# A change to a kernel

A Trainium2 kernel in Tile. Each change is traced through the code before it is run; then its result is given, and at the end why.

## The inputs

From the reference program:

~~~python
D_MODEL = 1024
BATCH = 1
SEQ = 128
DEPTH = 2
DEC_BATCH = 1
DEC_SEQ = 256
PAST_LEN = 128
GRID_W = 64
N_DIR = 2
D_MIX = D_MODEL
GROUP_W = D_MIX // 4
HEAD_DIM = 64
N_HEADS_G = GROUP_W // HEAD_DIM
D_FF = 4 * D_MODEL
MOD_CH = 6
NORM_EPS = 1e-6
LB_FLOOR = 1e-30
RW_LORA_W = 16
RW_LORA_A = 16
RW_LORA_G = 32
RW_GN_EPS = 64e-5
RW_COLS = 3 * GROUP_W + N_DIR * RW_LORA_W + N_DIR * RW_LORA_A + RW_LORA_G
RW_SPLITS = [GROUP_W, 2 * GROUP_W, 3 * GROUP_W, 3 * GROUP_W + N_DIR * RW_LORA_W,
             3 * GROUP_W + N_DIR * RW_LORA_W + N_DIR * RW_LORA_A]
HG_CHUNK = 16
HG_COLS = 5 * GROUP_W
SSD_GROUPS = 2
SSD_STATE = 128
SSD_CHUNK = 64
SS_CONV_CH = GROUP_W + 2 * SSD_GROUPS * SSD_STATE
SS_COLS = GROUP_W + SS_CONV_CH + N_DIR * N_HEADS_G
LRU_C = 8.0
LR_COLS = 2 * GROUP_W
CONV_W = 4
CONV_PAD_L = 2
CONV_PAD_R = 1
P_IN = RW_COLS + HG_COLS + SS_COLS + LR_COLS
kernel_name = 'hybrid_bidir_recurrent_diffusion_step'
_first_inputs = setup_inputs
~~~

The reference program's inputs, by name, type and shape:

~~~text
x_prompt: float32 [1, 128, 1024]
x_sample: float32 [1, 256, 1024]
state_rwkv: float32 [1, 2, 2, 4, 64, 64]
state_hgrn: float32 [1, 2, 2, 4, 64, 64]
state_ssd: float32 [1, 2, 2, 4, 64, 128]
state_lru: float32 [1, 2, 2, 256]
c: float32 [1, 1024]
c_ctx: float32 [1024]
mod_w: float32 [2, 1024, 6144]
mod_b: float32 [2, 6144]
norm_g: float32 [2, 4, 1024]
w_in: float32 [2, 1024, 3688]
w_out: float32 [2, 1024, 1024]
rw_mu: float32 [2, 864]
rw_w0: float32 [2, 2, 256]
rw_w2: float32 [2, 2, 16, 256]
rw_a0: float32 [2, 2, 256]
rw_a2: float32 [2, 2, 16, 256]
rw_g2: float32 [2, 32, 256]
rw_kk: float32 [2, 256]
rw_ka: float32 [2, 256]
rw_rk: float32 [2, 4, 64]
rw_ln_w: float32 [2, 256]
rw_ln_b: float32 [2, 256]
hg_lb: float32 [2, 2, 256]
hg_norm: float32 [2, 256]
ss_conv_w: float32 [2, 4, 768]
ss_conv_b: float32 [2, 768]
ss_dt_bias: float32 [2, 2, 4]
ss_A_log: float32 [2, 2, 4]
ss_D: float32 [2, 4]
ss_norm: float32 [2, 256]
lr_conv_w: float32 [2, 4, 256]
lr_conv_b: float32 [2, 256]
lr_wa: float32 [2, 2, 4, 64, 64]
lr_ba: float32 [2, 2, 256]
lr_wx: float32 [2, 2, 4, 64, 64]
lr_bx: float32 [2, 2, 256]
lr_lam: float32 [2, 2, 256]
mlp_w1: float32 [2, 1024, 4096]
mlp_w2: float32 [2, 4096, 1024]
~~~

## The kernel

This version passes the check below. Parts that the changes do not touch are left out, as marked.

~~~python
import math
from contextlib import ExitStack, contextmanager
import numpy as np
import concourse.bass as bass
import concourse.tile as tile
from concourse import mybir
from concourse._compat import with_exitstack
F32 = mybir.dt.float32
F32R = mybir.dt.float32r
I32 = mybir.dt.int32
AF = mybir.ActivationFunctionType
OP = mybir.AluOpType
AX = mybir.AxisListType
PSUM = bass.MemoryType.PSUM
L = 2
D = 1024
NCTX, NLAT, NT = 128, 256, 384
KT = D // 128
NFF = 32
EPS = 1e-6
GN_EPS = 64e-5
DECAY = math.exp(-0.5)
GELU_C = math.sqrt(2.0 / math.pi)
GAP = 386
NSTASH, HELD, MW = 7, 3, 3
RIGHT = ("hgrn", "ssd", "lru")
ROUND, URGENT, MODS, PSTEP, FIRST = 3000, 24, 0.4, 4, 4
ORD = 9
EARLY, BESIDE = (((0, 1), (0, 2), (1, 0)), ()), (((1, 1), (1, 2)), ())
FRESH = 2
CONV = tuple(range(17, 23)) + (25, 26)
TOK = (0, 130, 258)
LEVELS = (1, 2, 4, 8, 16, 32)
RW0, HG0, SS0, LR0 = 0, 864, 2144, 3176
def _tile_columns():
    r = lambda a, n=128: list(range(a, a + n))
    t = [r(RW0 + 768, 96) + r(SS0 + 1024, 8)]
    t += [r(RW0 + 256), r(RW0 + 384), r(RW0), r(RW0 + 128), r(RW0 + 512), r(RW0 + 640)]
    for p in range(2):
        for part in (2, 3, 0, 1, 4):
            t.append(r(HG0 + part * 256 + p * 128))
    t += [r(SS0 + 256 + 128 * i) for i in range(6)] + [r(SS0 + 128 * i) for i in range(2)]
    t += [r(LR0 + 256 + 128 * i) for i in range(2)] + [r(LR0 + 128 * i) for i in range(2)]
    return t
COLS = _tile_columns()
NTILE = len(COLS)
GROUPS = ("rwkv", "hgrn", "ssd", "lru")
T_HG, T_SS, T_LR = 7, 17, 25
_r = sum((list(range(*{"hgrn": (T_HG, T_SS), "ssd": (T_SS, T_LR), "lru": (T_LR, NTILE)}[k])) for k in RIGHT), [])
ORDER = [0, 1, 3, 5] + _r[:ORD] + [2, 4, 6] + _r[ORD:]
# ... lines 51 to 55 left out
    same = hp == hj
# ... lines 57 to 78 left out
CONST = _constants()
COFF = {}
# ... lines 81 to 84 left out
NCONST = _o
POFF = {}
# ... lines 87 to 92 left out
NPAR = _o
def layout(i):
# ... lines 95 to 117 left out
    for g, nm in enumerate(("lr_wa", "lr_wx")):
# ... lines 119 to 123 left out
    par = np.zeros((L, 128, NPAR), np.float32)
    def put(nm, v):
        off, n = POFF[nm]
        par[:, :, off:off + n] = v
# ... lines 128 to 135 left out
    for nm, src in (("w0", "rw_w0"), ("a0", "rw_a0"), ("kk", "rw_kk"), ("ka", "rw_ka"), ("rk", "rw_rk"),
                    ("lnw", "rw_ln_w"), ("lnb", "rw_ln_b"), ("hgn", "hg_norm"), ("ssn", "ss_norm"),
                    ("scb", "ss_conv_b"), ("lcb", "lr_conv_b"), ("ba", "lr_ba"), ("bx", "lr_bx"),
                    ("lam", "lr_lam"), ("lb", "hg_lb")):
# ... lines 140 to 154 left out
OUTS = {"yp": (NCTX, D), "ys": (NLAT, D), "n_rw": (128, L, 2, 2, 64), "n_hg": (128, L, 2, 2, 64),
        "n_ss": (128, L, 2, 256), "n_lr": (128, L, 2, 2)}
def returned(r):
    rw = r["n_rw"].reshape(2, 64, L, 2, 2, 64).transpose(2, 3, 4, 0, 5, 1).reshape(1, L, 2, 4, 64, 64)
    hg = r["n_hg"].reshape(2, 64, L, 2, 2, 64).transpose(2, 3, 4, 0, 1, 5).reshape(1, L, 2, 4, 64, 64)
    ss = r["n_ss"].transpose(1, 2, 3, 0).reshape(1, L, 2, 4, 64, 128)
    lr = r["n_lr"].transpose(1, 2, 3, 0).reshape(1, L, 2, 256)
    return (r["yp"].reshape(1, NCTX, D), r["ys"].reshape(1, NLAT, D),
            *(np.ascontiguousarray(v) for v in (rw, hg, ss, lr)))
def finished(flow):
    try:
        while True:
            next(flow)
    except StopIteration as e:
        return e.value
class Tensor:
    def __init__(self, tc):
        self.tc, self.engine, self.last = tc, tc.nc.tensor, None
        self.ordered, self.ns = False, 0.0
    def put(self, ins, left, right):
        size = lambda v: math.prod(v.shape[1:])
        if left.dtype == F32R:
            self.ns += 13 + size(right) / 2.4
        elif size(left) == 32:
            self.ns += 250
        elif left.shape[0] == 64:
            self.ns += size(right) * 0.92
        else:
            self.ns += max(224, size(right) * 2.2)
        if self.ordered:
            if self.last is not None:
                self.tc.add_manual_dep(ins.ins, self.last.name, mybir.DependencyInfo(
                    mybir.DependencyClass.NoSync, mybir.DependencyReason.DATA), reason="order of the trace")
            self.last = ins.ins
        return ins
    def matmul(self, out, left, right, **k):
        return self.put(self.engine.matmul(out, left, right, **k), left, right)
    def transpose(self, out, left, right):
        return self.put(self.engine.transpose(out, left, right), left, right)
class Trunk:
    def __init__(self, ctx, tc, a, o):
        self.ctx, self.tc, self.nc, self.a, self.o = ctx, tc, tc.nc, a, o
        nc = tc.nc
        self.T, self.V, self.S, self.G = Tensor(tc), nc.vector, nc.scalar, nc.gpsimd
        pool = lambda name, **k: ctx.enter_context(tc.tile_pool(name=name, **k))
        self.keep = pool("keep", bufs=1)
        self.lay = pool("lay", bufs=1)
        self.wts = pool("wts", bufs=2)
# ... lines 203 to 205 left out
        self.ps = pool("ps", bufs=2, space=PSUM)
        self.n = 0
    def name(self, s):
        self.n += 1
        return f"{s}_{self.n}"
    BANKS = {"pj": 2, "md": 1, "r0": 1, "r1": 1, "r2": 1, "h": 2}
    def bank(self, tag=None):
        if tag is None:
            tag = self.ring[0]
            self.ring.append(self.ring.pop(0))
        return self.ps.tile([128, 512], F32, tag=tag, bufs=self.BANKS[tag], name=self.name(tag))
    def small(self, n, tag, dt=F32, bufs=None):
        k = {} if bufs is None else {"bufs": bufs}
        return self.tiny.tile([128, n], dt, tag=tag, name=self.name(tag), **k)
    def c(self, nm):
        o, n = COFF[nm]
        return self.cst[:, o:o + n]
    def p(self, nm, i=None, n=1):
        o, w = POFF[nm]
        if i is None:
            return self.par[self.l][:, o:o + w]
        return self.par[self.l][:, o + i:o + i + n]
    def rsqrt(self, m, n, tag):
        V = self.V
# ... lines 230 to 233 left out
        V.tensor_scalar(b, m.bitcast(I32), 1, None, op0=OP.logical_shift_right)
        V.tensor_scalar(y.bitcast(I32), b, -1.0, float(0x5F3759DF), op0=OP.mult, op1=OP.add)
        V.tensor_scalar(mh, m, -0.5, None, op0=OP.mult)
        for _ in range(3):
# ... lines 238 to 244 left out
    def start(self):
        nc, a = self.nc, self.a
        self.cst = self.keep.tile([128, NCONST], F32, name="cst")
        nc.sync.dma_start(self.c("ident"), a["cst"][:, 0:128])
        self.par = [self.keep.tile([128, NPAR], F32, name=f"par{l}") for l in range(L)]
        self.csil = self.keep.tile([128, KT, 32], F32, name="csil")
        cond = self.lay.tile([128, KT, 32], F32, tag="row", name="cond")
        nc.sync.dma_start(cond, a["cond"])
        self.home = [a["xp"], a["xs"][0:128], a["xs"][128:256]]
        sg = self.lay.tile([128, KT, 32], F32, tag="mb", name="condsg")
        self.S.activation(sg, cond, AF.Sigmoid)
        self.V.tensor_mul(self.csil, cond, sg)
        self.onec = self.c("ones")[:, 0:1]
        self.pick = self.keep.tile([128, 16], F32R, name="pick")
        h = self.begin()
        self.reset = self.keep.tile([128, NT], F32, name="reset")
        self.G.memset(self.reset, 1.0)
        self.G.memset(self.reset.rearrange("p (c t) -> p c t", t=64)[:, :, 0], 0.0)
        return h
    def begin(self):
        nc, a, V, T = self.nc, self.a, self.V, self.T
        h = self.split_buffers()
        scale, sh = (self.lay.tile([128, KT, 2], F32, tag=t, name=self.name(t)) for t in ("scale", "sh"))
        W, nk = D // 2, KT // 2
        with self.tc.tile_pool(name="first", bufs=1) as pool, self.tc.tile_pool(name=self.name("np"), bufs=2) as self.np:
            ws, mbs, xs = [], [], []
            for f in range(2):
                for k in range(KT):
                    w = pool.tile([128, 2, W], F32, tag=f"w{f}_{k}", name=self.name("w"))
                    src = a["mod_w"][0, k * 128:k * 128 + 128, W * f:]
                    nc.sync.dma_start(w, bass.AP(tensor=src.tensor, offset=src.offset, ap=[[6 * D, 128], [D, 2], [1, W]]))
                    ws.append(w)
                    if f == 0 and k == 0:
                        for l in range(L):
                            nc.sync.dma_start(self.par[l], a["par"][l])
                    if f == 0 and k % 2 and k < 7:
                        t = k // 2
                        x = pool.tile([128, D], F32, tag=f"x{t}", name=self.name("x"))
                        nc.sync.dma_start(x, self.home[t])
                        xs.append(x)
                    if k == 5:
                        mb = self.np.tile([64, W], F32, tag="mb", name=self.name("mb"))
                        src = a["mod_b"][0]
                        nc.sync.dma_start(mb, bass.AP(tensor=src.tensor, offset=src.offset + W * f,
                                                      ap=[[D, 2], [0, 32], [1, W]]))
                        mbs.append(mb)
            banks = {t: [self.bank(b) for b in bs] for t, bs in enumerate((("r0", "r1"), ("r2", "h"), ("h", "md")))}
            self.parameters()
            for t in range(3):
                self.turn_over(xs[t], banks[t])
            for f in range(2):
                ps = self.bank("pj")
                for k in range(KT):
                    for i in range(2):
                        T.matmul(ps[32 * i:32 * i + 32, :W], self.csil[:, k, :], ws[f * KT + k][:, i, :],
                                 start=k == 0, stop=k == KT - 1)
                row = self.np.tile([64, W], F32, tag="row", name=self.name("row"))
                V.tensor_add(row, ps[0:64, :W], mbs[f])
                pt = self.bank("pj")
                for q in range(nk):
                    T.transpose(pt[:, q * 64:q * 64 + 64], row[:, q * 128:q * 128 + 128], self.c("ident")[0:64, 0:64])
                v = pt[:, 0:64 * nk].rearrange("p (q i r) -> p q i r", q=nk, i=2)
                ks = slice(nk * f, nk * f + nk)
                self.S.activation(sh[:, ks, :], v[:, :, 0, 0:2], AF.Copy)
                off = POFF["g1"][0] + nk * f
                V.scalar_tensor_tensor(scale[:, ks, :], v[:, :, 1, 0:2], 1.0,
                                       self.par[0][:, off:off + nk, None].to_broadcast([128, nk, 2]), op0=OP.add, op1=OP.mult)
                for t in range(3):
                    self.modulate(t, ks, banks[t], *h, scale, sh)
        return h
    def state(self, nm, sh):
        t = self.mp.tile([128] + sh, F32, tag=nm, name=self.name(nm))
        self.nc.sync.dma_start(t, self.a[nm][:, self.l])
        return t
    def unit(self, src, pool=None, bufs=2):
        raw = self.wts.tile([128, 1024], F32, tag="raw", name=self.name("raw"), bufs=2)
        self.nc.sync.dma_start(raw, src)
        return self.split_tile(pool or self.wts, "w", raw, 1024, bufs)
    def prepare(self, srcs):
        self.fresh = [self.unit(src, self.ahead, FRESH) for src in srcs]
    def rows_steps(self, w, h, last=None):
        ps = self.bank("pj")
        (whi, wlo), (hhi, hlo) = w, h
        steps = [(w, x, k) for k in range(KT) for w, x in ((whi, hhi), (whi, hlo), (wlo, hhi))]
        cuts = [lambda v: v]
        if last is not None:
            others = slice(0, 3, 2) if last == 1 else slice(0, 2)
            cuts = [lambda v, s=s: v.rearrange("p (t c) -> p t c", t=3)[:, s, :] for s in (others, slice(last, last + 1))]
        for cut in cuts:
            out = cut(ps[:, :NT])
            for i, (w, x, k) in enumerate(steps):
                self.T.matmul(out, w[:, k * 128:k * 128 + 128], cut(x[:, k, :]), start=i == 0, stop=i == 3 * KT - 1)
                if cut is cuts[-1] and i % PSTEP == PSTEP - 1 and i < 3 * KT - 1:
                    yield
        return ps
    def rows_by_tokens(self, w, h, last):
        return finished(self.rows_steps(w, h, last))
    def projection(self, l, n, h):
        early = l and n in ORDER[:FRESH]
        w = self.fresh.pop(0) if early else self.unit(self.a["win"][l, n])
        ps = yield from self.rows_steps(w, h, 2 if early else None)
        t = self.stash.tile([128, GAP + 3], F32, tag="st", name=self.name("st"), bufs=NSTASH)
        if n in CONV:
            for c0, c1 in ((0, 2), (130, 132), (388, 389)):
                self.G.memset(t[:, c0:c1], 0.0)
            self.S.activation(t[:, 2:130], ps[:, :128], AF.Copy)
            self.S.activation(t[:, 132:388], ps[:, 128:NT], AF.Copy)
        else:
            self.S.activation(t[:, :NT], ps[:, :NT], AF.Copy)
        self.made[n] = t
        self.turns.append(n)
        yield
    def tokens_by_cols(self, acc, w, x, t, first, last):
        (whi, wlo), (xh, xl) = w, x
        s = slice(t * 128, t * 128 + 128)
        for a, ww, st, sp in ((xh, whi, first, False), (xh, wlo, False, False), (xl, whi, False, last)):
            for n in range(2):
                self.T.matmul(acc[n], a[:, s], ww[:, n * 512:n * 512 + 512], start=st, stop=sp)
    def accumulate(self, acc, parts, first, held=0, pool=None):
        n = len(parts) - held
        for i, (src, x) in enumerate(parts[:n]):
            w = self.unit(src)
            for t in range(3):
                self.tokens_by_cols(acc[t], w, x, t, first and i == 0, False)
        kept = [(self.unit(src, *((pool, held - 2) if i < held - 2 else ())), x) for i, (src, x) in enumerate(parts[n:])]
        def finish(t):
            for i, (w, x) in enumerate(kept):
                self.tokens_by_cols(acc[t], w, x, t, first and i + n == 0, i == held - 1)
            return acc[t]
        return finish
    def modulation(self, l, g, hold, pool, bank="md", bufs=MW):
        nc, a = self.nc, self.a
        ps = self.bank(bank)
        mb = self.lay.tile([128, 512], F32, tag="mb", name=self.name("mb"))
        src = a["mod_b"][l]
        nc.sync.dma_start(mb, bass.AP(tensor=src.tensor, offset=src.offset + 2048 * g,
                                      ap=[[512, 4], [0, 32], [1, 512]]))
        for k in range(KT):
            w = []
            for q in range(2):
                w.append(pool.tile([128, 2, 512], F32, tag="mw", name=self.name("mw"), bufs=bufs))
                c = 2048 * g + 1024 * q
                nc.sync.dma_start(w[q].rearrange("p j c -> p (j c)"), a["mod_w"][l, k * 128:k * 128 + 128, c:c + 1024])
            for j in range(4):
                self.T.matmul(ps[32 * j:32 * j + 32, :], self.csil[:, k, :], w[j // 2][:, j % 2, :], start=k == 0, stop=k == KT - 1)
            if k < KT - 1:
                yield
        row = self.lay.tile([128, 512], F32, tag="row", name=self.name("row"))
        self.V.tensor_add(row, ps, mb)
        def put(nm, t, j):
            hold[nm] = self.tc.dram_tile([2, D], F32, name=self.name(nm))
            for jj in range(2):
                nc.sync.dma_start(hold[nm][:, 512 * jj:512 * jj + 512], t[32 * (j + jj):32 * (j + jj) + 2, :])
        def scaled(nm, j, gi, plus):
            gp = self.lay.tile([128, 512], F32, tag="mb", name=self.name("gp"))
            src = a["norm_g"][l, gi]
            r = slice(32 * j, 32 * j + 64)
            nc.sync.dma_start(gp[r, :], bass.AP(tensor=src.tensor, offset=src.offset, ap=[[512, 2], [0, 32], [1, 512]]))
            self.V.scalar_tensor_tensor(gp[r, :], row[r, :], plus, gp[r, :], op0=OP.add, op1=OP.mult)
            put(nm, gp, j)
        if g == 0:
            put("sh1", row, 0)
            scaled("sc1", 2, 0, 1.0)
        elif g == 1:
            scaled("g1", 0, 1, 0.0)
            put("sh2", row, 2)
        else:
            scaled("sc2", 0, 2, 1.0)
            scaled("g2", 2, 3, 0.0)
        yield
    def inverse_rms(self, halves):
        acc = self.small(2, "nacc", bufs=6)
        for i, v in enumerate(halves):
            junk = self.np.tile([128, 512], F32, tag="junk", name=self.name("junk"), bufs=1)
            self.S.activation(junk, v, AF.Square, scale=1.0 / 32, accum_out=acc[:, i:i + 1])
        V = self.V
        m, mh, y, t = (self.small(1, n, bufs=6) for n in ("nm", "nh", "ny", "nt"))
        V.tensor_scalar(m, acc[:, 0:1], EPS, None, op0=OP.add)
        self.S.activation(y, acc[:, 1:2], AF.Sqrt, bias=m)
        V.tensor_scalar(mh, acc[:, 1:2], m, -0.5, op0=OP.add, op1=OP.mult)
        V.reciprocal(y, y)
        V.scalar_tensor_tensor(t, y, mh, y, op0=OP.mult, op1=OP.mult)
        V.scalar_tensor_tensor(y, t, 1.5, y, op0=OP.add, op1=OP.mult)
        return y
    def split_buffers(self):
        return tuple(self.hp.tile([128, KT, NT], F32R, tag=t, name=self.name(t)) for t in ("hhi", "hlo"))
    def turn_over(self, x, banks):
        r = self.inverse_rms([x[:, 512 * n:512 * n + 512] for n in range(2)])
        diag = self.np.tile([128, 128], F32, tag="diag", name=self.name("diag"))
        self.V.tensor_scalar(diag, self.c("ident"), r, None, op0=OP.mult)
        for k in range(KT):
            c = slice(k % 4 * 128, k % 4 * 128 + 128)
            self.T.matmul(banks[k // 4][:, c], x[:, k * 128:k * 128 + 128], diag, start=True, stop=True)
    def modulate(self, t, ks, banks, hhi, hlo, scale, sh):
        j = 0 if t == 0 else 1
        s = slice(t * 128, t * 128 + 128)
        h = self.np.tile([128, ks.stop - ks.start, 128], F32, tag="h", name=self.name("h"), bufs=3)
        for k in range(ks.start, ks.stop):
            pt = banks[k // 4][:, k % 4 * 128:k % 4 * 128 + 128]
            self.S.activation(hhi[:, k, s], pt, AF.Identity, bias=sh[:, k, j:j + 1], scale=scale[:, k, j:j + 1])
            self.V.tensor_scalar(h[:, k - ks.start, :], pt, scale[:, k, j:j + 1], sh[:, k, j:j + 1], op0=OP.mult, op1=OP.add)
        self.V.tensor_sub(hlo[:, ks, s], h, hhi[:, ks, s].bitcast(F32))
    def prenorm(self, x, t, pt, hhi, hlo, scale, sh):
        j = 0 if t == 0 else 1
        halves = [x[:, 512 * q:512 * q + 512] for q in range(2)]
        for q in range(2):
            pick = self.pick[:, 8 * j + 4 * q:8 * j + 4 * q + 4, None].to_broadcast([128, 4, 128])
            self.T.matmul(pt[q], sh, pick, start=True, stop=False)
        xs = []
        for q in range(2):
            xs.append(self.np.tile([128, 512], F32, tag=f"xs{q}", name=self.name("xs"), bufs=1))
            (self.G if q else self.V).tensor_mul(xs[q], halves[q], scale[:, j, 512 * q:512 * q + 512])
        r = self.inverse_rms(halves)
        diag = self.np.tile([128, 128], F32, tag="diag", name=self.name("diag"))
        self.V.tensor_scalar(diag, self.c("ident"), r, None, op0=OP.mult)
        s = slice(t * 128, t * 128 + 128)
        for q in range(2):
            for i in range(4):
                c = slice(i * 128, i * 128 + 128)
                self.T.matmul(pt[q][:, c], xs[q][:, c], diag, start=False, stop=i == 3)
            k = slice(4 * q, 4 * q + 4)
            v = pt[q].rearrange("p (k t) -> p k t", k=4)
            self.S.activation(hhi[:, k, s], v, AF.Copy)
            self.V.tensor_sub(hlo[:, k, s], v, hhi[:, k, s].bitcast(F32))
    def postnorm(self, x, acc, gate, t):
        j = 0 if t == 0 else 1
        ys = []
        for n in range(2):
            y = self.np.tile([128, 512], F32, tag="pn", name=self.name("pn"), bufs=3)
            self.V.tensor_mul(y, acc[n], gate[:, j, 512 * n:512 * n + 512])
            ys.append(y)
        r = self.inverse_rms(acc)
        for n in range(2):
            v = x[:, 512 * n:512 * n + 512]
            self.V.scalar_tensor_tensor(v, ys[n], r, v, op0=OP.mult, op1=OP.add)
    def acc_banks(self, tags):
        return [[self.bank(b) for b in bs] for bs in tags]
    def split_tile(self, pool, tag, v, n, bufs=1):
        hi = pool.tile([128, n], F32R, tag=tag + "h", name=self.name(tag + "h"), bufs=bufs)
        lo = pool.tile([128, n], F32R, tag=tag + "l", name=self.name(tag + "l"), bufs=bufs)
        self.S.activation(hi, v, AF.Copy)
        self.V.tensor_sub(lo, v, hi.bitcast(F32))
        return hi, lo
    def mlp(self, l, h, fp, held, pool, tags, beside):
        a, acc = self.a, None
        for half in range(2):
            parts = []
            for f in range(NFF // 2):
                n = half * 16 + f
                w = self.fresh.pop(0) if n < FRESH else self.unit(a["w1"][l, n])
                ps = self.rows_by_tokens(w, h, 1 if n < FRESH else None)
                r = fp.tile([128, NT], F32, tag="relu", name=self.name("relu"), bufs=2)
                self.S.activation(r, ps[:, :NT], AF.Relu)
                self.V.tensor_mul(r, r, r)
                parts.append((a["w2"][l, n], self.split_tile(fp, f"f{f}", r, NT)))
                next(beside, None)
            for _ in beside:
                pass
            acc = acc or self.acc_banks(tags)
            finish = self.accumulate(acc, parts, half == 0, half * held, pool)
        return finish
    @contextmanager
    def residual(self, gate, then, order, side="left", bufs=3):
        nc = self.nc
        rows = lambda v: bass.AP(tensor=v.tensor, offset=v.offset, ap=[[0, 128], [D, 2], [1, D]])
        with self.tc.tile_pool(name=self.name("np"), bufs=2, side=side, reuse_waits="tile") as self.np:
            home, queue, x = self.home, list(order), {}
            def load():
                t = queue.pop(0)
                x[t] = self.np.tile([128, D], F32, tag="x", name=self.name("x"), bufs=bufs)
                nc.sync.dma_start(x[t], home[t])
            for _ in range(bufs):
                load()
            g = self.np.tile([128, 2, D], F32, tag="gate", name=self.name("gate"), bufs=1)
            nc.sync.dma_start(g, rows(gate))
            if then:
                self.home = [self.tc.dram_tile([128, D], F32, name=self.name("xd")) for t in range(3)]
                h = self.split_buffers()
                scale = self.np.tile([128, 2, D], F32, tag="scale", name=self.name("scale"), bufs=1)
                nc.sync.dma_start(scale, rows(then[1]))
                raw, sh = (self.np.tile([128, 128], dt, tag=t, name=self.name(t), bufs=1) for t, dt in (("shr", F32), ("sh", F32R)))
                self.G.memset(raw, 0.0)
                for r in (0, 32):
                    nc.sync.dma_start(raw[r:r + 2 * KT], then[0].rearrange("j (k c) -> (j k) c", c=128))
                self.S.activation(sh, raw, AF.Copy)
                self.V.tensor_sub(sh[32:64], raw[32:64], sh[32:64].bitcast(F32))
            else:
                self.home, h = [self.o["yp"], self.o["ys"][0:128], self.o["ys"][128:256]], None
            def step(t, acc, tags):
                self.postnorm(x[t], acc, g, t)
                for c in [slice(0, D)] if then else [slice(0, 512), slice(512, D)]:
                    nc.sync.dma_start(self.home[t][:, c], x[t][:, c])
                if then:
                    self.prenorm(x[t], t, [self.bank(b) for b in tags], *h, scale, sh)
                if queue:
                    load()
            yield step, h
    def layer(self, l, h):
        a = self.a
        self.l = l
        self.lora = None
        pool = lambda nm, side="left": self.tc.tile_pool(name=f"{nm}{l}", bufs=1, side=side, reuse_waits="tile")
        with pool("mo") as self.mo:
            h = self.mixers(l, h)
        with pool("ff") as fp, pool("kf", "right") as kf, ExitStack() as more:
            beside = iter(())
            if BESIDE[l]:
                beside = self.modulations(BESIDE[l], more.enter_context(pool("mf", "right")), 8)
            tags = ("r0", "r1"), ("r2", "h"), ("h", "md")
            finish = self.mlp(l, h, fp, HELD, kf, tags, beside)
            then = None
            if l + 1 < L:
                self.prepare(a["win"][l + 1, n] for n in ORDER[:FRESH])
                self.l, n = l + 1, self.mods[l + 1]
                then = n["sh1"], n["sc1"]
            with self.residual(self.mods[l]["g2"], then, range(3), bufs=2) as (step, h):
                for t in range(3):
                    step(t, finish(t), tags[t])
        return h
    def run(self):
        self.mods = [{} for _ in range(L)]
        h = self.start()
        for l in range(L):
            h = self.layer(l, h)
    def softplus(self, x, n, tag):
        V = self.V
        y, t, q = (self.small(n, tag + k) for k in ("y", "t", "q"))
        V.tensor_scalar(t, x, -1.0, None, op0=OP.mult)
        V.tensor_tensor(t, t, x, op=OP.max)
        self.S.activation(y, t, AF.Exp, scale=-1.0)
        V.tensor_scalar(t, y, 2.0, None, op0=OP.add)
# ... lines 576 to 581 left out
        V.scalar_tensor_tensor(q, q, 1.0, y, op0=OP.add, op1=OP.mult)
        V.tensor_scalar(t, x, 0.0, None, op0=OP.max)
        V.scalar_tensor_tensor(q, q, 2.0, t, op0=OP.mult, op1=OP.add)
        return q
    def parameters(self):
        V, S = self.V, self.S
        keep = lambda n, nm: self.keep.tile([128, n], F32, name=nm)
        par = lambda l, nm: self.par[l][:, POFF[nm][0]:POFF[nm][0] + POFF[nm][1]]
        self.spn, self.aneg, self.kab = [], [], []
        for l in range(L):
            x = self.small(4, "px")
            V.tensor_scalar(x, par(l, "lam"), -1.0, None, op0=OP.mult)
            t = keep(4, f"spn{l}")
            V.tensor_scalar(t, self.softplus(x, 4, "sp"), -8.0, None, op0=OP.mult)
            self.spn.append(t)
# ... lines 597 to 626 left out
    def mt(self, shape, tag, bufs=1, dt=F32):
        return self.mp.tile(shape, dt, tag=tag, name=self.name(tag), bufs=bufs)
    def conv(self, x, w, b, out):
        self.S.activation(out, x[:, 0:GAP], AF.Identity, bias=b, scale=w[0])
        for j in range(1, 4):
            self.V.scalar_tensor_tensor(out, x[:, j:j + GAP], w[j], out, op0=OP.mult, op1=OP.add)
    def lru(self, l):
        V, S, T = self.V, self.S, self.T
# ... lines 635 to 641 left out
        yb = out = self.mo.tile([128, 2, NT], F32, tag="o_lr", name=self.name("o_lr"))
# ... lines 643 to 661 left out
        V.scalar_tensor_tensor(t, r, 1.0, t, op0=OP.add, op1=OP.mult)
# ... lines 663 to 682 left out
        V.tensor_scalar(y2, y2, 0.044715, 1.0, op0=OP.mult, op1=OP.add)
        V.tensor_mul(y2, y2, yb)
        S.activation(y2, y2, AF.Tanh, scale=GELU_C)
        V.scalar_tensor_tensor(yb, y2, 1.0, yb, op0=OP.add, op1=OP.mult)
# ... lines 687 to 693 left out
    def heads(self, out, lhsT, rhs, start=True, stop=True):
        for r in (slice(0, 64), slice(64, 128)):
            self.T.matmul(out[r], lhsT[r], rhs[r], start=start, stop=stop)
    def flips(self, out, z):
        for r in (slice(0, 64), slice(64, 128)):
            self.T.matmul(out[r], z[r], self.c("stack")[r], start=True, stop=True)
    def lora_tile(self):
        if self.lora is None:
            self.lora = self.rwkv_shift(0, (yield from self.need(0)), self.mo.tile([128, NT], F32, tag="lora", name=self.name("lora")))
            self.S.activation(self.lora[0:32, :], self.lora[0:32, :], AF.Tanh)
            self.S.activation(self.lora[64:96, :], self.lora[64:96, :], AF.Sigmoid)
        return self.lora
    def shift_parameters(self):
        V = self.V
        self.omu, self.mua, self.mub = self.small(7, "omu"), self.small(3, "mua"), self.small(3, "mub")
        V.tensor_scalar(self.omu, self.p("mu"), -1.0, 1.0, op0=OP.mult, op1=OP.add)
        for j, n in enumerate((4, 2, 6)):
            V.tensor_mul(self.mua[:, j:j + 1], self.p("mu", n), self.c("mix")[:, j:j + 1])
            V.tensor_sub(self.mub[:, j:j + 1], self.p("mu", n), self.mua[:, j:j + 1])
    def channel_rms(self, vs, sqt):
        T = self.T
# ... lines 715 to 730 left out
    def ssd(self, l):
        V, S, T = self.V, self.S, self.T
# ... lines 733 to 786 left out
        out = self.mo.tile([128, 2, NT], F32, tag="o_ss", name=self.name("o_ss"))
# ... lines 788 to 799 left out
        def state_change(d, i):
            xw = self.mt([128, 4, 64], "sxw")
            V.tensor_mul(xw, xt[i].rearrange("p (h e) -> p h e", h=4),
                         w4[:, d, i, :, None].to_broadcast([128, 4, 64]))
            yield 1
            ps = self.bank()
            for g in range(2):
                T.matmul(ps[:, g * 128:g * 128 + 128], bt[i][:, g * 128:g * 128 + 128],
                         xw[:, 2 * g:2 * g + 2, :], start=True, stop=True)
            return ps
# ... lines 810 to 878 left out
    def hgrn(self, l):
        V, S, T, G = self.V, self.S, self.T, self.G
# ... lines 881 to 884 left out
        W = 2 * (NT + 32)
        def across(z, d, n, o=0):
            return z[:, o:o + 2 * n].rearrange("p (i x) -> p i x", i=2)[:, :, 0:d]
        def sides(z, h, lo=0, hi=NT):
            v = across(z, hi, NT + h)[:, :, lo:hi]
            return v.rearrange("p i (b u t) -> p b i u t", u=2, t=h)[:, :, :, 0, :]
        out = self.mo.tile([128, 2, NT], F32, tag="o_hg", name=self.name("o_hg"))
        os, gs = [out[:, p, :] for p in range(2)], []
        for p in range(2):
            F, K, Q = (self.mt([128, W], n) for n in ("hF", "hK", "hQ"))
# ... lines 895 to 996 left out
    def rwkv_shift(self, n, raw, out):
        V = self.V
        raw = raw[:, :NT]
        V.tensor_scalar(out, raw, self.omu[:, n:n + 1], None, op0=OP.mult)
        mu = self.p("mu", n)
        first = {2: 1, 4: 0, 6: 2}.get(n)
        ma = mu if first is None else self.mua[:, first:first + 1]
        mb = None if first is None else self.mub[:, first:first + 1]
        c = lambda z, a, b: z[:, a:b]
        g = lambda z, a, b: z[:, NCTX:].rearrange("p (r w) -> p r w", w=64)[:, :, a:b]
        def add(kind, m):
            o, i = {"prev": (c(out, 1, 128), c(raw, 0, 127)), "next": (c(out, 0, 127), c(raw, 1, 128)),
                    "left": (g(out, 1, 64), g(raw, 0, 63)), "right": (g(out, 0, 63), g(raw, 1, 64)),
                    "up": (c(out, 192, 384), c(raw, 128, 320)), "down": (c(out, 128, 320), c(raw, 192, 384))}[kind]
            V.scalar_tensor_tensor(o, i, m, o, op0=OP.mult, op1=OP.add)
# ... lines 1012 to 1017 left out
    def rwkv(self, l):
        V, S, T, G, nc = self.V, self.S, self.T, self.G, self.nc
# ... lines 1020 to 1024 left out
        la = yield from self.lora_tile()
        def lora(slot, p, t=slice(0, NT)):
            r = slice(32 * (slot // 2), 32 * (slot // 2) + 32)
            c = (slot % 2) * 256 + p * 128
            ps = self.bank()
            ps = ps[:, :t.stop - t.start]
            T.matmul(ps, lw[r, c:c + 128], la[r, t], start=True, stop=True)
            return ps
        out = self.outs["rwkv"] = self.mo.tile([128, 2, NT], F32, tag="o_rw", name=self.name("o_rw"))
# ... lines 1034 to 1036 left out
        def vecs(p, d):
            v = yield from self.rwkv_vectors(l, p, d, lora, ready[p], ks[p])
            self.scans[p, d] = v, ready[p][4], s0[:, d, p, :], y[p], nst[:, d, p, :]
# ... lines 1040 to 1056 left out
    def rwkv_inputs(self, p):
        V, S, T = self.V, self.S, self.T
# ... lines 1059 to 1061 left out
        for n, nm in ((1 + p, "k"), (3 + p, "r"), (5 + p, "v")):
# ... lines 1063 to 1071 left out
        ps = self.bank()
# ... lines 1073 to 1076 left out
        ps = self.bank()
# ... lines 1078 to 1085 left out
        ps = self.bank()
# ... lines 1087 to 1090 left out
    def rwkv_bonus(self, p, ready, ks):
        kt, rt, vt, kk, vc = ready
        b = self.mt([128, NT], "rb", 3)
        self.V.scalar_tensor_tensor(b, rt, self.p("rk", p), ks, op0=OP.mult, op1=OP.mult)
        yield 1
        ps = self.bank()
        self.T.matmul(ps[:, :NT], self.c("bd"), b, start=True, stop=True)
        self.V.tensor_mul(vt, vt, ps[:, :NT])
    def rwkv_output(self, p, lora, bonus, ytok, out, g=None):
        V, S, T = self.V, self.S, self.T
# ... lines 1101 to 1106 left out
        V.tensor_reduce(sm, y, axis=AX.X, op=OP.add)
        V.scalar_tensor_tensor(y, sm[:, :, None].to_broadcast([128, n, 64]), -1.0 / 64, y, op0=OP.mult, op1=OP.add)
        S.activation(sq, y, AF.Square)
        V.tensor_reduce(vr, sq, axis=AX.X, op=OP.add)
# ... lines 1111 to 1114 left out
        ps = self.bank()
# ... lines 1116 to 1122 left out
    def rwkv_vectors(self, l, p, d, lora, ready, ks):
        V, S, G = self.V, self.S, self.G
# ... lines 1125 to 1130 left out
        V.tensor_tensor_scan(seq, self.reset, seq, 0.0, op0=OP.mult, op1=OP.add)
# ... lines 1132 to 1142 left out
    def rwkv_thread(self, w):
        while self.groups:
            p, d, g = self.groups.pop(0)
            yield lambda: (p, d) in self.scans
            yield from self.rwkv_group(w, p, d, g)
    def rwkv_group(self, w_, p, d, g):
        V, S, T = self.V, self.S, self.T
        vecs, vc, s0, y, nst = self.scans[p, d]
        vc, y = vc[:, 2 * g:2 * g + 2, :], y[:, 2 * g:2 * g + 2, :]
        before = {0: None, 1 + d: s0}
# ... lines 1153 to 1165 left out
        ps, pt = self.bank(), self.bank()
# ... lines 1167 to 1180 left out
        first = self.c("fb"[d] + "1").rearrange("p (x t) -> p x t", x=2)
# ... lines 1182 to 1249 left out
        ps = self.bank()
# ... lines 1251 to 1263 left out
    def projections(self, l, h):
        order = list(ORDER)
        while order:
            while len(self.turns) >= NSTASH and self.turns[-NSTASH] not in self.taken:
                yield False
            n = order.pop(0)
            if l == 0 and n == ORDER[2]:
                self.nc.sync.dma_start(self.cst[:, 128:], self.a["cst"][:, 128:])
                self.S.activation(self.pick, self.c("pick"), AF.Copy)
            for _ in self.projection(l, n, h):
                yield True
    def modulations(self, parts, pool, bufs=MW):
        for k, g in parts:
            for _ in self.modulation(k, g, self.mods[k], pool, bufs=bufs):
                yield True
    def need(self, n):
        yield lambda: n in self.made
        self.taken.add(n)
        return self.made[n]
    def mixers(self, l, h):
        self.outs, self.made, self.turns, self.taken = {}, {}, [], set()
        self.scans, self.scanned, self.left = {}, set(), {}
        self.groups = [(p, d, g) for p in range(2) for d in range(2) for g in ((0, 2, 1) if d else (0, 1, 2))]
        self.ring = ["r0", "r1", "r2", "h", "h"] + ([] if EARLY[l] else ["md"])
        pool = lambda nm, side: self.tc.tile_pool(name=f"{nm}{l}", bufs=1, side=side, reuse_waits="tile")
        def right():
            for nm in RIGHT:
                with pool(nm, "right") as self.mp:
                    self.outs[nm] = yield from getattr(self, nm)(l)
        with pool("st", "left") as self.stash, pool("rwkv", "left") as rwkv, ExitStack() as aside:
            mods = aside.enter_context(pool("mod", "right"))
            flow = {"proj": self.projections(l, h), "mods": self.modulations(EARLY[l], mods)}
            lanes = {"t0": self.rwkv_thread(0), "t1": self.rwkv_thread(1), "t2": self.rwkv_thread(2),
                     "rwkv": self.rwkv(l), "right": right()}
            room, kind, waits = dict.fromkeys(lanes, rwkv), dict.fromkeys(lanes, 0), {}
            self.T.ordered = True
            def visit(k):
                if k in waits and not waits[k]():
                    return False
                self.mp = room.get(k)
                try:
                    while True:
                        step = next(lanes[k])
                        if not callable(step):
                            waits.pop(k, None)
                            kind[k] = step
                            break
                        waits[k] = step
                        if not step():
                            break
                except StopIteration:
                    del lanes[k]
                room[k] = self.mp
                return True
            def supply(f, goal, most=1 << 30):
                n = 0
                while self.T.ns < goal and n < most and next(flow[f], False):
                    n += 1
                return n
            supply("proj", self.T.ns + 1e9, FIRST * 24 // PSTEP)
            n, tail, made = 0, None, 0
            while lanes:
# ... lines 1326 to 1340 left out
                if tail is None:
                    made += supply("mods", begin + ROUND if n * MODS > made else 0, 1)
                    got = supply("proj", begin + ROUND)
                    if "right" in waits:
                        got += supply("proj", begin + 1e9, URGENT // PSTEP - got)
                    assert seen or got, (l, n, list(lanes))
# ... lines 1347 to 1350 left out
    def tail(self, l):
        a, m = self.a, self.mods[l]
        tags, tiles = (("pj", "pj"), ("h", "h"), ("md", "r2")), (0, 2, 1)
        acc = self.acc_banks(tags)
        def split(v, n):
            hi, lo = (self.stash.tile([128, GAP + 3], F32, tag="st", name=self.name("o"), bufs=NSTASH)[:, :n].bitcast(F32R)
                      for _ in range(2))
            self.S.activation(hi, v, AF.Copy)
            self.V.tensor_sub(lo, v, hi.bitcast(F32))
            return hi, lo
# ... lines 1361 to 1371 left out
        self.T.ordered = False
        w = self.unit(a["wout"][l, 1])
        with self.residual(m["g1"], (m["sh2"], m["sc2"]), tiles, "right", 2) as (step, self.normed):
# ... lines 1375 to 1380 left out
def trunk_kernel(ctx, tc, a, o):
    Trunk(ctx, tc, a, o).run()
def build(shapes):
    import concourse.bacc as bacc
    nc = bacc.Bacc("TRN2", target_bir_lowering=False, num_devices=1, dynamic_dma_scratch_size=1024)
    a = {k: nc.dram_tensor(f"in_{k}_dram", s, F32, kind="ExternalInput").ap() for k, s in shapes.items()}
    o = {k: nc.dram_tensor(f"out_{k}_dram", s, F32, kind="ExternalOutput").ap() for k, s in OUTS.items()}
    with tile.TileContext(nc) as tc:
        trunk_kernel(tc, a, o)
    return nc
def kernel(**inputs):
    from concourse.bass_utils import run_bass_kernel_spmd
    arrays = layout(inputs)
    nc = build({k: v.shape for k, v in arrays.items()})
    r = run_bass_kernel_spmd(nc, [{f"in_{k}_dram": v for k, v in arrays.items()}], core_ids=[0])
    return returned({k: r.results[0][f"out_{k}_dram"] for k in OUTS})
~~~

## The check

Each version is built for the chip and then run in the instruction-level simulator with its race detector on. The run must end, and the outputs must be finite and agree with the reference within bounds. A version can fail by a data race, a semaphore race, a deadlock, NaN or inf, wrong values, a read of memory that it has not written, or a refusal by the build. The simulator fills memory that was never written with NaN and refuses most reads of bytes that still belong to an earlier tile. Tile gives a tile its slot at its first write; tiles of one tag take their slots in the order in which the code first writes them, while other ready work may be reordered; a deadlock over slots is found when the kernel is built.

## Change 1, to the kernel above

~~~diff
--- before.py
+++ after.py
@@ -26,7 +26,9 @@
 RIGHT = ("hgrn", "ssd", "lru")
 ROUND, URGENT, MODS, PSTEP, FIRST = 3000, 24, 0.4, 4, 4
 ORD = 9
-EARLY, BESIDE = (((0, 1), (0, 2), (1, 0)), ()), (((1, 1), (1, 2)), ())
+NAMES = ("sh1", "sc1", "g1", "sh2", "sc2", "g2")
+EARLY, BESIDE = (((0, 2, 512), (0, 4, 256)), ()), (((1, 2, 512),), ())
+SUMS = ((1, 0), (1, 1), (0, 5), (1, 4)), ((1, 5),)
 FRESH = 2
 CONV = tuple(range(17, 23)) + (25, 26)
 TOK = (0, 130, 258)
@@ -255,6 +257,9 @@
         self.S.activation(sg, cond, AF.Sigmoid)
         self.V.tensor_mul(self.csil, cond, sg)
         self.onec = self.c("ones")[:, 0:1]
+        self.unit1 = self.keep.tile([128, 64], F32, name="unit1")
+        self.G.memset(self.unit1, 0.0)
+        self.G.memset(self.unit1[:, 31:32], 1.0)
         self.pick = self.keep.tile([128, 16], F32R, name="pick")
         h = self.begin()
         self.reset = self.keep.tile([128, NT], F32, name="reset")
@@ -360,58 +365,77 @@
         for a, ww, st, sp in ((xh, whi, first, False), (xh, wlo, False, False), (xl, whi, False, last)):
             for n in range(2):
                 self.T.matmul(acc[n], a[:, s], ww[:, n * 512:n * 512 + 512], start=st, stop=sp)
-    def accumulate(self, acc, parts, first, held=0, pool=None):
+    def accumulate(self, acc, parts, first, held=0, pool=None, along=iter(())):
         n = len(parts) - held
         for i, (src, x) in enumerate(parts[:n]):
             w = self.unit(src)
             for t in range(3):
                 self.tokens_by_cols(acc[t], w, x, t, first and i == 0, False)
+            next(along, None)
         kept = [(self.unit(src, *((pool, held - 2) if i < held - 2 else ())), x) for i, (src, x) in enumerate(parts[n:])]
         def finish(t):
             for i, (w, x) in enumerate(kept):
                 self.tokens_by_cols(acc[t], w, x, t, first and i + n == 0, i == held - 1)
             return acc[t]
         return finish
-    def modulation(self, l, g, hold, pool, bank="md", bufs=MW):
-        nc, a = self.nc, self.a
-        ps = self.bank(bank)
-        mb = self.lay.tile([128, 512], F32, tag="mb", name=self.name("mb"))
-        src = a["mod_b"][l]
-        nc.sync.dma_start(mb, bass.AP(tensor=src.tensor, offset=src.offset + 2048 * g,
-                                      ap=[[512, 4], [0, 32], [1, 512]]))
+    def modulation(self, l, v, W, hold, pool, bufs=MW):
+        ps = self.bank("md")[:, :W]
+        mb = self.modulation_bias(l, v, W, self.lay)
         for k in range(KT):
             w = []
-            for q in range(2):
-                w.append(pool.tile([128, 2, 512], F32, tag="mw", name=self.name("mw"), bufs=bufs))
-                c = 2048 * g + 1024 * q
-                nc.sync.dma_start(w[q].rearrange("p j c -> p (j c)"), a["mod_w"][l, k * 128:k * 128 + 128, c:c + 1024])
+            for q in range(W // 256):
+                w.append(pool.tile([128, 1024], F32, tag="mw", name=self.name("mw"), bufs=bufs))
+                c = 1024 * (v + q)
+                self.nc.sync.dma_start(w[q], self.a["mod_w"][l, k * 128:k * 128 + 128, c:c + 1024])
             for j in range(4):
-                self.T.matmul(ps[32 * j:32 * j + 32, :], self.csil[:, k, :], w[j // 2][:, j % 2, :], start=k == 0, stop=k == KT - 1)
+                q, c = divmod(j * W, 1024)
+                self.T.matmul(ps[32 * j:32 * j + 32, :], self.csil[:, k, :], w[q][:, c:c + W], start=k == 0, stop=k == KT - 1)
             if k < KT - 1:
                 yield
-        row = self.lay.tile([128, 512], F32, tag="row", name=self.name("row"))
+        self.modulated(l, v, W, hold, ps, mb, self.lay)
+        yield
+    def modulation_sums(self, l, v, hold, pool, bufs=3):
+        V, T, W = self.V, self.T, 256
+        mb = self.modulation_bias(l, v, W, pool)
+        acc = pool.tile([128, 2, 1024], F32, tag="ma", name=self.name("ma"), bufs=2)
+        for k in range(KT):
+            w = pool.tile([128, 1024], F32, tag="ms", name=self.name("ms"), bufs=bufs)
+            self.nc.sync.dma_start(w, self.a["mod_w"][l, k * 128:k * 128 + 128, 1024 * v:1024 * v + 1024])
+            for r in range(2):
+                c = self.csil[:, k, r:r + 1]
+                if k:
+                    V.scalar_tensor_tensor(acc[:, r, :], w, c, acc[:, r, :], op0=OP.mult, op1=OP.add)
+                else:
+                    V.tensor_scalar(acc[:, r, :], w, c, None, op0=OP.mult)
+                if r == 0 or k < KT - 1:
+                    yield
+        ps = self.bank("pj")[:, :W]
+        for j in range(4):
+            for r in range(2):
+                T.matmul(ps[32 * j:32 * j + 32, :], self.unit1[:, 31 - r:63 - r], acc[:, r, j * W:j * W + W], start=r == 0, stop=r == 1)
+        self.modulated(l, v, W, hold, ps, mb, pool)
+        yield
+    def modulation_bias(self, l, v, W, pool):
+        mb = pool.tile([128, 512], F32, tag="mb", name=self.name("mb"))[:, :W]
+        src = self.a["mod_b"][l]
+        self.nc.sync.dma_start(mb, bass.AP(tensor=src.tensor, offset=src.offset + 1024 * v, ap=[[W, 4], [0, 32], [1, W]]))
+        return mb
+    def modulated(self, l, v, W, hold, ps, mb, pool):
+        nc, a = self.nc, self.a
+        row = pool.tile([128, 512], F32, tag="row", name=self.name("row"))[:, :W]
         self.V.tensor_add(row, ps, mb)
-        def put(nm, t, j):
+        n = 1024 // W
+        for q in range(W // 256):
+            nm, j, t = NAMES[v + q], q * n, row
+            r = slice(32 * j, 32 * (j + n))
+            if nm[:2] != "sh":
+                t = pool.tile([128, 512], F32, tag="mb", name=self.name("gp"))[:, :W]
+                src = a["norm_g"][l, {"sc1": 0, "g1": 1, "sc2": 2, "g2": 3}[nm]]
+                nc.sync.dma_start(t[r, :], bass.AP(tensor=src.tensor, offset=src.offset, ap=[[W, n], [0, 32], [1, W]]))
+                self.V.scalar_tensor_tensor(t[r, :], row[r, :], 1.0 if nm[:2] == "sc" else 0.0, t[r, :], op0=OP.add, op1=OP.mult)
             hold[nm] = self.tc.dram_tile([2, D], F32, name=self.name(nm))
-            for jj in range(2):
-                nc.sync.dma_start(hold[nm][:, 512 * jj:512 * jj + 512], t[32 * (j + jj):32 * (j + jj) + 2, :])
-        def scaled(nm, j, gi, plus):
-            gp = self.lay.tile([128, 512], F32, tag="mb", name=self.name("gp"))
-            src = a["norm_g"][l, gi]
-            r = slice(32 * j, 32 * j + 64)
-            nc.sync.dma_start(gp[r, :], bass.AP(tensor=src.tensor, offset=src.offset, ap=[[512, 2], [0, 32], [1, 512]]))
-            self.V.scalar_tensor_tensor(gp[r, :], row[r, :], plus, gp[r, :], op0=OP.add, op1=OP.mult)
-            put(nm, gp, j)
-        if g == 0:
-            put("sh1", row, 0)
-            scaled("sc1", 2, 0, 1.0)
-        elif g == 1:
-            scaled("g1", 0, 1, 0.0)
-            put("sh2", row, 2)
-        else:
-            scaled("sc2", 0, 2, 1.0)
-            scaled("g2", 2, 3, 0.0)
-        yield
+            for i in range(n):
+                nc.sync.dma_start(hold[nm][:, W * i:W * i + W], t[32 * (j + i):32 * (j + i) + 2, :])
     def inverse_rms(self, halves):
         acc = self.small(2, "nacc", bufs=6)
         for i, v in enumerate(halves):
@@ -485,7 +509,7 @@
         self.S.activation(hi, v, AF.Copy)
         self.V.tensor_sub(lo, v, hi.bitcast(F32))
         return hi, lo
-    def mlp(self, l, h, fp, held, pool, tags, beside):
+    def mlp(self, l, h, fp, held, pool, tags, beside, room, sums):
         a, acc = self.a, None
         for half in range(2):
             parts = []
@@ -498,10 +522,15 @@
                 self.V.tensor_mul(r, r, r)
                 parts.append((a["w2"][l, n], self.split_tile(fp, f"f{f}", r, NT)))
                 next(beside, None)
+                if half or f:
+                    next(sums, None)
             for _ in beside:
                 pass
+            room.close()
             acc = acc or self.acc_banks(tags)
-            finish = self.accumulate(acc, parts, half == 0, half * held, pool)
+            finish = self.accumulate(acc, parts, half == 0, half * held, pool, sums)
+        for _ in sums:
+            pass
         return finish
     @contextmanager
     def residual(self, gate, then, order, side="left", bufs=3):
@@ -547,11 +576,11 @@
         with pool("mo") as self.mo:
             h = self.mixers(l, h)
         with pool("ff") as fp, pool("kf", "right") as kf, ExitStack() as more:
-            beside = iter(())
-            if BESIDE[l]:
-                beside = self.modulations(BESIDE[l], more.enter_context(pool("mf", "right")), 8)
+            mf, half = more.enter_context(pool("mf", "right")), more.enter_context(ExitStack())
+            beside = self.modulations(BESIDE[l], half.enter_context(pool("mg", "right")), 8)
+            sums = (step for k, v in SUMS[l] for step in self.modulation_sums(k, v, self.mods[k], mf))
             tags = ("r0", "r1"), ("r2", "h"), ("h", "md")
-            finish = self.mlp(l, h, fp, HELD, kf, tags, beside)
+            finish = self.mlp(l, h, fp, HELD, kf, tags, beside, half, sums)
             then = None
             if l + 1 < L:
                 self.prepare(a["win"][l + 1, n] for n in ORDER[:FRESH])
@@ -1273,8 +1302,8 @@
             for _ in self.projection(l, n, h):
                 yield True
     def modulations(self, parts, pool, bufs=MW):
-        for k, g in parts:
-            for _ in self.modulation(k, g, self.mods[k], pool, bufs=bufs):
+        for k, v, W in parts:
+            for _ in self.modulation(k, v, W, self.mods[k], pool, bufs):
                 yield True
     def need(self, n):
         yield lambda: n in self.made
~~~

### Trace

1. The hunks in order.
- Constants: `NAMES`; `EARLY[0]=((0,2,512),(0,4,256))`; `BESIDE[0]=((1,2,512),)`; `SUMS[0]=((1,0),(1,1),(0,5),(1,4))`, `SUMS[1]=((1,5),)`.
- `start`: keep tile `unit1` [128,64], two GpSimd memsets.
- `accumulate`: `next(along, None)` after each unheld part.
- `modulation`: takes v and W, bank "md", tag "mw" [128,1024].
- New `modulation_sums`: tags "ma" (bufs 2), "ms" (bufs 3), bank "pj".
- New `modulation_bias`, `modulated`: tags "mb", "row" in `lay` or `mf`, DRAM tiles in `hold`.
- `mlp`: steps `sums`, `room.close()`, drains `sums`.
- `layer`: pools "mf" and "mg" on the right for both layers.
- `modulations`: unpacks three values.

2. Is every name written before it is read? Layer 0 sh1/sc1 come from `begin`. EARLY gives `mods[0]` g1, sh2 (v=2, q=0,1) and sc2 (v=4), which `tail` reads as `m["g1"], (m["sh2"], m["sc2"])`. The drain of the "mods" flow lies in left-out lines of `mixers`; the flow shrinks from 24 steps to 16. BESIDE gives `mods[1]` g1, sh2. SUMS[0] gives `mods[1]` sh1, sc1, sc2 and `mods[0]` g2. SUMS[1] gives `mods[1]` g2. All are traced before `n["sh1"], n["sc1"]` and `self.mods[l]["g2"]` are read, because `for _ in sums` ends `mlp`. All ten needed vectors have a writer.

3. `modulation`, W=512, v=2. Tiles w[0], w[1] load columns 2048 and 3072. `divmod(j*512,1024)` gives (0,0), (0,512), (1,0), (1,512), the old g=1 layout. The bias offset is 2048 with `[[512,4],[0,32],[1,512]]`. In `modulated` n=2: q=0 is g1 on rows 0:64 with plus 0.0 and norm_g index 1; q=1 is sh2, j=2, stored from `row` partitions 64 and 96. This equals the old g==1 branch.

4. W=256, v=4. One w tile, columns 4096:5120. Block j reads c=256j and writes PSUM partitions 32j:32j+32. The bias `[[256,4],[0,32],[1,256]]` at 4096 gives block j its columns. n=4, r=0:128, gp is norm_g[l,2] in four blocks, plus 1.0. Stores i=0..3 take partitions 32i:32i+2 to columns 256i. The four groups sit in four quadrants, and the Trainium skill, PSUM — Partial Sum Buffer, states that groups in different quadrants of one bank are independent and that different column tiles may write one bank. All use K=128, so there is one row tile.

5. `modulation_sums` arithmetic. k=0 writes `acc[:, r, :] = w * csil[:,k,r]`; k=1..7 add in place, so acc[p,r,c] sums over k. The selector `unit1[:, 31-r:63-r]` is columns 31:63 for r=0, with the one at index 0, and 30:62 for r=1, with the one at index 1. r=0 with start writes 32 rows: row 0 is the partition sum, the others zero. r=1 adds its sum into row 1 and zero into row 0. Both matmuls cover the same partitions and columns, so the bits are set for the add. `tensor_add(row, ps, mb)` reads 128×256, all written. Rows 0 and 1 match `csil` columns 0 and 1, as in the matmul form. `unit1` is zeroed and then set before any read; Tile orders the two memsets, and each Q7 core touches only its own partitions.

6. Operands. The Vector ops have fp32 SBUF inputs from partition 0 and a [128,1] scalar. `tensor_add` has one PSUM input. The gp op reads `row[r]` and `t[r]` from the same start partition. `self.T.ordered` is False after `tail`, so no manual edges arise.

7. Step counts. One vector yields 15 times in the loop and once at the end: 16, so layer 0 needs 64. Supply: half 0 f=1..15 gives 15, accumulate 16, half 1 16, accumulate 13, drain 4: total 64. Call 16 falls after part 0 of the first accumulate, call 32 after f=0 of half 1, call 48 after part 0 of the second accumulate, call 64 in the drain.

8. Does "pj" with 2 slots deadlock? At call 32 the previous pj tile was read by `Relu` before the yield. At calls 16, 48 and 64 no projection tile is open. The sums tile is written by 8 matmuls and read by `tensor_add` within the same step. Acc banks use r0, r1, r2, h, h, md, never pj. The pj bank is a separate tile, so its start flags touch no acc bank. The md tile of `beside` ends at `for _ in beside` before `acc_banks`. No cycle.

9. Tag "mb" in `mf`, bufs=1. Vector 1 (sh1): mb loads at call 1, is read at call 16, no gp. Vector 2: mb is traced at call 17, after that read. At call 32 gp takes the slot after `tensor_add` has read mb. Vector 3's mb at call 33 waits on gp's four stores, traced earlier on the sync queue. Each waiter follows its releaser in trace order. In `lay`, gp of g1 follows mb in the same way, and q=1 uses only `row`. "row", "ma" and "ms" release on readers traced before the next writer: ms k=3 needs k=0, r=1, six steps earlier.

10. Pool order. The right side opens kf, mf, mg; `room.close()` frees mg first after half 0, and the second close finds an empty stack. `beside` is exhausted, so mg gets no later tile. `half` and then mf exit with `more`, then kf: stack order holds. In layer 1 mg opens without any tile; the Trainium skill does not say how the builder treats an empty pool. In the passing kernel `mixers` opens "mod" for the empty `EARLY[1]`, so the build has accepted such a pool.

11. Space per partition. Old right-side pool: 8×4 KiB = 32 KiB. New: mg 32 KiB plus mf = ma 2×8 + ms 3×4 + mb 2 + row 2 = 32 KiB, plus 256 B for `unit1`. Growth is 32.25 KiB while mg is open. Printed tiles in half 0, in KiB: cst and par unknown, csil 1, reset 1.5, lay about 4.2, wts 24, hhi/hlo 24, ahead at tags wh/wl 2×2×4 = 16, ff 16×2×1.5+3 = 51, kf 8, mf 32, mg 32: about 194 if hp has one buffer. The scratch is 1 KiB (`dynamic_dma_scratch_size=1024`) against 224 KiB active, which leaves about 29 KiB for cst, par, parameters and tiny. Later mg gives way to the residual np pool: x 8, gate 8, scale 8, shr/sh 1, junk 2, diag 1, xs 4, pn 6 = 38 KiB, so about 200 KiB. The old kernel held 32 KiB of "mf" in that phase too, so that phase grows only by `unit1`. The definitions of hp, ahead, tiny and NCONST are left out, so no full total can be formed.

12. Weighing. Values, coverage, PSUM flags and slot order close on printed lines. The riskiest new access is the sums write into "pj" amid open acc groups; it closes because `ps = self.bank("pj")[:, :W]` is a separate tile that touches no acc bank, and it is written and read within one step. The open risk is SBUF space in half 0 of layer 0, where mf and mg coexist. The printed sum leaves room, and the np phase, 6 KiB larger in printed tiles, is within 256 B of one that fits. A refusal for space is possible but not shown. The version is expected to pass.

Verdict before the run: it passes the check (chance of passing: 70 in 100).

### Result

The version passed the check. It also gave the right result on a Trainium2 chip.

## Why change 1 passed

A near version deadlocked:

~~~text
DeadlockException: Deadlock detected!
Tile gp_1176_5893 (needed by I-5894, InstDMACopy from kernel.py::434) is waiting for a slot of tag 'mb' of pool 'lay' (bufs=1); all of that tag's slots are held by mb_1116_5600.
Tile x_1538_7845 (needed by I-7846, InstDMACopy from kernel.py::544) is waiting for a slot of tag 'x' of pool 'np_1505' (bufs=2); all of that tag's slots are held by x_1506_7748, x_1507_7750.
Tile row_1250_6266 (needed by I-6267, InstTensorTensor from kernel.py::426) is waiting for a slot of tag 'row' of pool 'lay' (bufs=1); all of that tag's slots are held by row_1175_5891.
[cut]
~~~

From that version to this one (the hunks that bear on the fault; one other is left out):

~~~diff
--- before.py
+++ after.py
@@ -393,9 +393,9 @@
             if k < KT - 1:
                 yield
-        self.modulated(l, v, W, hold, ps, mb)
+        self.modulated(l, v, W, hold, ps, mb, self.lay)
         yield
     def modulation_sums(self, l, v, hold, pool, bufs=3):
         V, T, W = self.V, self.T, 256
-        mb = self.modulation_bias(l, v, W)
+        mb = self.modulation_bias(l, v, W, pool)
         acc = pool.tile([128, 2, 1024], F32, tag="ma", name=self.name("ma"), bufs=2)
         for k in range(KT):
@@ -414,14 +414,14 @@
             for r in range(2):
                 T.matmul(ps[32 * j:32 * j + 32, :], self.unit1[:, 31 - r:63 - r], acc[:, r, j * W:j * W + W], start=r == 0, stop=r == 1)
-        self.modulated(l, v, W, hold, ps, mb)
+        self.modulated(l, v, W, hold, ps, mb, pool)
         yield
-    def modulation_bias(self, l, v, W):
-        mb = self.lay.tile([128, 512], F32, tag="mb", name=self.name("mb"))[:, :W]
+    def modulation_bias(self, l, v, W, pool):
+        mb = pool.tile([128, 512], F32, tag="mb", name=self.name("mb"))[:, :W]
         src = self.a["mod_b"][l]
         self.nc.sync.dma_start(mb, bass.AP(tensor=src.tensor, offset=src.offset + 1024 * v, ap=[[W, 4], [0, 32], [1, W]]))
         return mb
-    def modulated(self, l, v, W, hold, ps, mb):
+    def modulated(self, l, v, W, hold, ps, mb, pool):
         nc, a = self.nc, self.a
-        row = self.lay.tile([128, 512], F32, tag="row", name=self.name("row"))[:, :W]
+        row = pool.tile([128, 512], F32, tag="row", name=self.name("row"))[:, :W]
         self.V.tensor_add(row, ps, mb)
         n = 1024 // W
@@ -430,5 +430,5 @@
             r = slice(32 * j, 32 * (j + n))
             if nm[:2] != "sh":
-                t = self.lay.tile([128, 512], F32, tag="mb", name=self.name("gp"))[:, :W]
+                t = pool.tile([128, 512], F32, tag="mb", name=self.name("gp"))[:, :W]
                 src = a["norm_g"][l, {"sc1": 0, "g1": 1, "sc2": 2, "g2": 3}[nm]]
                 nc.sync.dma_start(t[r, :], bass.AP(tensor=src.tensor, offset=src.offset, ap=[[W, n], [0, 32], [1, W]]))
~~~

Slot order of the one-slot tags "mb" and "row" was the weak place. In half 0 of layer 0, `mlp` interleaves `next(beside, None)` with `next(sums, None)`, and each flow holds its `mb` across many yields.

In the near version both flows drew from `self.lay`. `beside` loads its `mb` at f=0, and the first sums vector traces its `mb` at f=1. At f=7 `beside` writes `row` and needs `gp`, which has tag "mb". The sums `mb` is ahead of it and is freed only by `tensor_add(row, ps, mb)` at sums step 16. That add needs the "row" slot, which `beside` frees only after the `scalar_tensor_tensor` on `gp`.

The message shows this cycle: gp_1176 waits on mb_1116, and row_1250 waits on row_1175. Counting the `self.name` calls in `mlp` places mb_1116 and row_1250 in sums: the sums `mb` at f=1 comes 59 names before the `row` of `beside` at f=7 (1116 and 1175), and the sums `row` at step 16 comes 74 names after `gp` (1176 and 1250). The wait of x_1538 likely follows from it.

The rule is Tile's, and the message shows it: same-tag tiles take slots in written order, and a slot returns after the last reader. `self.modulation_bias(l, v, W, pool)` and `self.modulated(l, v, W, hold, ps, mb, pool)` move the sums tiles to `mf`, so each pool serves one sequential flow. The original kernel kept these tags in `lay` safely because `modulations` ran one part at a time.

The trace in hindsight. The forecast was right. Step 9 decided it by tracing "mb" in `mf` and in `lay` separately, though it never named the interleaving of `beside` and `sums` as the danger; step 12 ranked "pj" above it.

Step 9's "six steps earlier" is false: k=0, r=1 is call 2 and the k=3 load is call 7, so five. Step 11's "grows only by `unit1`" holds for layer 0 alone: layer 1 had no "mf" before and now has one of up to 32 KiB.

Steps 2 and 11 rested on left-out lines, step 10 on a precedent in the passing kernel. The result settles SBUF space, the empty "mg" pool and the drain of "mods".

To carry over. When a change interleaves two generators that call the same helper, list every bufs=1 tag that each holds across a yield and check that the two flows take it from different pools, or that no later tile of one flow waits behind a tile of the other whose reader needs a slot the first still holds.
